# A change to a kernel

A Trainium2 kernel in Tile. Each change is traced through the code before it is run; then its result is given, and at the end why.

## The inputs

From the reference program:

~~~python
D_MODEL = 1024
BATCH = 1
SEQ = 1024
DEPTH = 1
DEC_BATCH = 8
DEC_SEQ = 1
PAST_LEN = 4096
PAGE_SIZE = 128
EXPAND = 2
D_MIX = EXPAND * D_MODEL
C_A = 3 * D_MIX // 8
HD_A = 64
H_A = C_A // HD_A
PATTERNS = ((128, 1), (512, 4), (2048, 16))
MAX_WINDOW = 2048
DIL_BLOCK = 128
C_B = D_MIX // 4
G_B = 8
SGU_CHUNK = 128
C_C = D_MIX - C_A - C_B
K_C = 128
H_C = C_C // K_C
V_C = C_C // H_C
HG_CHUNK = 16
SPLITS = (C_A,) * 4 + (C_B,) * 3 + (C_C,) * 4
N_IN = sum(SPLITS)
EPS = 1e-6
F32 = jnp.float32
kernel_name = 'hybrid_dilated_sgu_hgrn2_step'
_first_inputs = setup_inputs
_narrow_inputs = setup_inputs
_drawn_inputs = setup_inputs
def setup_inputs(seed: int = 0) -> dict:
    key = jax.random.key(seed)
    ks = jax.random.split(key, 18)
    nrm = jax.random.normal
    wbuf = min(MAX_WINDOW, PAST_LEN)
    return {
        'x_prompt': nrm(ks[0], (BATCH, SEQ, D_MODEL), F32),
        'x_sample': nrm(ks[1], (DEC_BATCH, DEC_SEQ, D_MODEL), F32),
        'cache_k': nrm(ks[2], (DEPTH, DEC_BATCH, wbuf, H_A, HD_A), F32),
        'cache_v': nrm(ks[3], (DEPTH, DEC_BATCH, wbuf, H_A, HD_A), F32),
        'state_hgrn': 0.5 * nrm(ks[4], (DEPTH, DEC_BATCH, H_C, K_C, V_C), F32),
        'norm_g': 1.0 + 0.02 * nrm(ks[5], (DEPTH, D_MODEL), F32),
        'w_in': nrm(ks[6], (DEPTH, D_MODEL, N_IN), F32) * D_MODEL ** -0.5,
        'q_norm_g': 1.0 + 0.02 * nrm(ks[7], (DEPTH, C_A), F32),
        'k_norm_g': 1.0 + 0.02 * nrm(ks[8], (DEPTH, C_A), F32),
        'sgu_ln_g': 1.0 + 0.02 * nrm(ks[9], (DEPTH, C_B), F32),
        'sgu_ln_b': 0.02 * nrm(ks[10], (DEPTH, C_B), F32),
        'sgu_w': nrm(ks[11], (DEPTH, G_B, SGU_CHUNK, SGU_CHUNK), F32) * SGU_CHUNK ** -0.5,
        'sgu_b': 0.02 * nrm(ks[12], (DEPTH, G_B, SGU_CHUNK), F32),
        'hgrn_lb_logits': 0.5 * nrm(ks[13], (DEPTH, C_C), F32),
        'hgrn_norm_g': 1.0 + 0.02 * nrm(ks[14], (DEPTH, C_C), F32),
        'w_out': nrm(ks[15], (DEPTH, D_MIX, D_MODEL), F32) * D_MIX ** -0.5,
    }
def setup_inputs(seed=0):
    import zlib
    import numpy as np
    out = dict(_first_inputs(seed))
    spreads = {}
    factors = {}
    for name, (base, spread) in spreads.items():
        noise = np.random.default_rng([zlib.crc32(name.encode()), seed]).standard_normal(out[name].shape)
        drawn = base * np.exp(spread * noise) if base else spread * noise
        out[name] = jnp.asarray(drawn.astype(out[name].dtype))
    for name, factor in factors.items():
        out[name] = (out[name] * factor).astype(out[name].dtype)
    return out
def setup_inputs(seed=0):
    out = dict(_narrow_inputs(seed))
    wider = {'q_norm_g': 12.0,
     'k_norm_g': 3.28,
     'sgu_ln_g': 3.24,
     'sgu_ln_b': 3.06,
     'sgu_b': 11.83,
     'hgrn_norm_g': 8.73}
    for name, times in wider.items():
        mean = out[name].mean()
        out[name] = (mean + times * (out[name] - mean)).astype(out[name].dtype)
    return out
def setup_inputs(seed=0):
    import zlib
    import numpy as np
    out = dict(_drawn_inputs(seed))
    spreads = {}
    factors = {'q_norm_g': 5.29}
    for name, (base, spread) in spreads.items():
        noise = np.random.default_rng([zlib.crc32(name.encode()), seed]).standard_normal(out[name].shape)
        drawn = base * np.exp(spread * noise) if base else spread * noise
        out[name] = jnp.asarray(drawn.astype(out[name].dtype))
    for name, factor in factors.items():
        out[name] = (out[name] * factor).astype(out[name].dtype)
    return out
~~~

## The kernel

This version passes the check below. Parts that the changes do not touch are left out, as marked.

~~~python
from contextlib import ExitStack
import numpy as np
import concourse.bass as bass
import concourse.tile as tile
from concourse import mybir
F32 = mybir.dt.float32
F32R = mybir.dt.float32r
BF16 = mybir.dt.bfloat16
U8 = mybir.dt.uint8
AF = mybir.ActivationFunctionType
ALU = mybir.AluOpType
AX = mybir.AxisListType
PSUM = bass.MemoryType.PSUM
DRAM = bass.MemoryType.DRAM
P = 128
D = 1024
KD = D // P
S = 1024
NT = S // P
NS = 8
L = S + NS
TC = L // 3
NW = 256
HA = 12
E = 64
CB = 512
HC = 6
EPS = 1e-6
WB = 2048
OFF_Q, OFF_K, OFF_V, OFF_AZ = 0, 768, 1536, 2304
OFF_BU, OFF_BV, OFF_BZ = 3072, 3584, 4096
OFF_CQ, OFF_CF, OFF_CI, OFF_CZ = 4608, 5376, 6144, 6912
# ... lines 33 to 39 stand in the diff
    c += ((d >= 0) & (d <= 512) & (d % 4 == 0))
    c += ((d >= 0) & (d <= 2048) & (d % 16 == 0))
    return c.astype(np.float32)
def shape_constants():
    i = np.arange(P)
    o = np.arange(NT)
    c = {}
    c["ident"] = np.eye(P, dtype=np.float32)
    c["cmask"] = _count(P * o[None, :, None] + i[None, None, :] - i[:, None, None])
    cq = _count(P * (NT - 1 - o)[None, :, None] + i[:, None, None] - i[None, None, :])
    c["nmask"] = np.where(cq > 0, 0.0, NEG).astype(np.float32)
    lm = np.zeros((P, len(LEVELS), 64), np.float32)
    for li, h in enumerate(LEVELS):
        t = (2 * h * np.arange(64 // h)[:, None] + h + np.arange(h)[None, :]).reshape(-1)
# ... lines 54 to 68 stand in the diff
    dbg = dbg or {}
    x_p = ins["x_prompt"][0]
    x_s = ins["x_sample"].rearrange("b o d -> (b o) d")
    w_in = ins["w_in"][0].rearrange("(k p) n -> p k n", p=P)
    def mm(out, lhsT, rhs, start, stop):
        nc.tensor.matmul(out, lhsT=lhsT, rhs=rhs, start=start, stop=stop)
    with tc.tile_pool(name="const", bufs=1) as cp, tc.tile_pool(name="sb", bufs=1) as sb, \
            tc.tile_pool(name="ps", bufs=1, space=PSUM) as pm:
        def wk(nm, shape=(P, L), dt=F32):
            return sb.tile(list(shape), dt, tag="wk", name=nm, bufs=N_WK)
        def inp(nm, shape=(P, L), dt=F32):
            return sb.tile(list(shape), dt, tag="in", name=nm, bufs=N_IN_SLOTS)
        def s2(nm, dt=F32, shape=(P, 512)):
# ... lines 82 to 87 stand in the diff
            return pm.tile([P, n], F32, tag=tag, name=nm, bufs=bufs)
        def p_proj(nm):
            return psum("proj", nm, 2)
        def p_tr(nm):
            return psum("tr", nm, 1)
        def p_st(nm):
# ... lines 94 to 101 stand in the diff
        table(EXPLN)
        def rstd(out, ss, scale, tmp):
            n = out.shape[0]
            nc.vector.tensor_scalar(tmp, ss, scale, EPS, ALU.mult, ALU.add)
            nc.scalar.activation(out, tmp, AF.Ln)
            nc.scalar.activation(out, out, AF.Exp, scale=-0.5)
            nc.vector.tensor_tensor(tmp, tmp, out, ALU.mult)
            nc.vector.tensor_tensor(tmp, tmp, out, ALU.mult)
            nc.vector.tensor_scalar(tmp, tmp, -0.5, 1.5, ALU.mult, ALU.add)
            nc.vector.tensor_tensor(out, out, tmp, ALU.mult)
        ident = cp.tile([P, P], F32, name="ident")
        nc.scalar.dma_start(ident, ins["ident"])
        ones = cp.tile([P, P], F32, name="ones")
# ... lines 115 to 119 left out
        ysT = cp.tile([P, 2 * KD, NS], F32, name="ysT")
        y_d = tc.dram_tile([2 * D, S], F32, name="y_scr")
        qkv_d = tc.dram_tile([3, NS, HA * E], F32, name="qkv_scr")
        last_dma = [None]
        def load_w(cols, nm):
            blk = []
            for i in range(KD // 2):
                raw = sb.tile([P, 2, NW], F32, tag="wraw", name=f"wr_{nm}_{i}", bufs=2)
                hi = sb.tile([P, 2, NW], F32R, tag="whi", name=f"wh_{nm}_{i}", bufs=6)
# ... lines 129 to 174 left out
        def proj_nat_s(blk, nm):
# ... lines 176 to 183 left out
            dst = small(f"sd_{nm}", NW, NS, tag="sdst")
# ... lines 185 to 196 left out
        cmask, nmask = (masks[:, i].rearrange("p a b -> p (a b)") for i in range(2))
        nc.gpsimd.dma_start(masks[:, 0], ins["cmask"])
        nc.gpsimd.dma_start(masks[:, 1], ins["nmask"])
        qkg = cp.tile([P, 2, 6], F32, name="qkg")
        nc.scalar.dma_start(qkg[:, 0, :], ins["q_norm_g"][0].rearrange("(a p) -> p a", p=P))
        nc.scalar.dma_start(qkg[:, 1, :], ins["k_norm_g"][0].rearrange("(a p) -> p a", p=P))
# ... lines 203 to 216 stand in the diff
                rstd(ss[:, 8:16], ss[:, 0:8], 1.0 / E, ss[:, 16:24])
                nat = nats[g // 2][:, 2 * (g % 2):2 * (g % 2) + 2, :]
                nc.vector.tensor_tensor(nat.rearrange("p a (b e) -> p (a b) e", e=E),
                                        ps.rearrange("p a (b e) -> p (a b) e", e=E),
                                        ss[:, 8:16, None].to_broadcast([P, 8, E]), ALU.mult)
                ko = small(f"ko{p}_{g}", 2 * P, tag="ko").rearrange("p (a b) -> p a b", a=2)
                nc.gpsimd.tensor_tensor(ko, nat[:, :, P:NW], kg[:, None, :].to_broadcast([P, 2, P]), ALU.mult)
# ... lines 224 to 232 stand in the diff
            V = []
            for j in range(2):
                vh = inp(f"vh{sp}_{j}", (P, NT, VW), F32R)
                vl = inp(f"vl{sp}_{j}", (P, NT, P), F32R)
                nc.gpsimd.memset(vh.rearrange("p t (h e) -> p t h e", h=2)[:, :, :, E].bitcast(F32), 1.0)
                V.append((vh, vl))
            for g in range(4):
# ... lines 240 to 246 stand in the diff
                for j in range(2):
                    vh, vl = V[j]
                    t2 = slice(2 * g, 2 * g + 2)
                    hi = vh[:, t2, :].rearrange("p a (h e) -> p a h e", h=2)[:, :, :, 0:E]
                    src = vr[:, :, j * P:(j + 1) * P].rearrange("p a (h e) -> p a h e", h=2)
                    nc.vector.tensor_copy(hi, src)
                    nc.gpsimd.tensor_tensor(vl[:, t2, :].rearrange("p a (h e) -> p a h e", h=2), src,
# ... lines 254 to 259 stand in the diff
            Z = [inp(f"az{sp}_{j}") for j in range(2)]
            for j in range(2):
                for c in range(3):
                    ps = p_proj(f"paz{sp}_{j}_{c}")
                    proj_T(blk, j * P, c, ps[:, :TC])
                    nc.scalar.copy(Z[j][:, c * TC:(c + 1) * TC], ps[:, :TC])
# ... lines 266 to 274 left out
        def qk_layout(p, nats):
            T = {(n, h): wk(f"{n}{p}_{h}", (P if n in ("KK", "QQ") else E + 1, S), F32R)
# ... lines 277 to 280 left out
            for w in (1, 0):
                for half in range(2):
# ... lines 283 to 285 left out
                    cs = slice(half * 512, half * 512 + 512)
                    for h in range(2):
# ... lines 288 to 292 left out
                        dst = a[o, cs] if w else T["Q1", h][0:E, cs]
                        nc.vector.scalar_tensor_tensor(dst, ps[r, :], g, a[r, cs].bitcast(F32), ALU.mult, ALU.subtract)
                        cp_dst = T["K1", h][0:E, cs] if w else a[o, cs]
                        nc.sync.dma_start(cp_dst.bitcast(F32), a[r, cs].bitcast(F32))
            return [[T[n, h] for n in ("KK", "QQ", "K1", "Q1")] for h in range(2)]
        def attn_head(p, h, tiles, V, z):
# ... lines 299 to 317 stand in the diff
                pv = p_pv(f"pv{p}_{h}_{qc}")
                nk = 4 * qc + 4
                for kb in range(nk):
                    q0 = max(kb, 4 * qc)
                    n = (4 * qc + 4 - q0) * P
                    qsl = slice(q0 * P, q0 * P + n)
                    nm = f"{p}_{h}_{qc}_{kb}"
                    st = p_st(f"st{nm}")
# ... lines 326 to 333 left out
                    nc.scalar.copy(phi[:, :n], e[:, :n])
                    nc.gpsimd.tensor_tensor(plo[:, :n], e[:, :n], phi[:, :n].bitcast(F32), ALU.subtract)
                    v1 = vh[:, kb, h * (E + 1):(h + 1) * (E + 1)]
                    c0 = (q0 - 4 * qc) * P
                    mm(pv[0:E + 1, c0:], v1, phi[:, :n], kb == 0, False)
                    mm(pv[0:E, c0:], vl[:, kb, h * E:(h + 1) * E], phi[:, :n], False, False)
# ... lines 340 to 353 stand in the diff
                attn_head(p, h, tiles[h], V, z)
            nc.sync.dma_start(y_d[p * P:(p + 1) * P, :], z[:, :S])
        def attention():
            for sp in range(3):
                n0 = qk_proj(2 * sp, blk_first if sp == 0 else None)
                V = v_proj(sp)
# ... lines 360 to 363 left out
        U32 = mybir.dt.uint32
        osT = cp.tile([P, HC, NS], F32, name="osT")
        zsT = cp.tile([P, HC, NS], F32, name="zsT")
        lmask = cp.tile([P, len(LEVELS), 64], BF16, name="lmask")
# ... lines 368 to 373 left out
        nc.scalar.dma_start(lg, ins["hgrn_lb_logits"][0].rearrange("(h v) -> v h", v=P))
        nc.vector.tensor_tensor(lb, lg, lg, ALU.subtract)
        nc.scalar.activation(lb, lb, AF.Exp)
        nc.vector.reciprocal(lb1, lb)
        nc.vector.tensor_tensor(lb, lb, lb1, ALU.mult)
        nc.vector.tensor_tensor(lb, lb, lb, ALU.subtract)
# ... lines 380 to 386 stand in the diff
        st_in = ins["state_hgrn"][0].rearrange("b h k v -> h k b v")
        st_new = outs["o_hs"][0].rearrange("b h k v -> h k b v")
        def c_proj_qf(h):
            blk = load_w([(OFF_CQ + h * P, P), (OFF_CF + h * P, P)], f"cqf{h}")
            f, q, kk = inp(f"f{h}"), inp(f"q{h}"), inp(f"k{h}")
            for j, dst in ((1, f), (0, q)):
                for c in range(3):
# ... lines 394 to 400 stand in the diff
                nc.scalar.activation(sg, q, AF.Sigmoid)
                table(EXPLN)
            nc.vector.tensor_tensor(q, q, sg, ALU.mult)
            nc.vector.tensor_scalar(kk, kk, lb1[:, h:h + 1], None, ALU.mult)
            nc.vector.tensor_scalar(f, f, lb1[:, h:h + 1], lb[:, h:h + 1], ALU.mult, ALU.add)
            return q, f, kk
        def c_proj_i(hp):
            blk = load_w([(OFF_CI + hp * NW, NW)], f"ci{hp}")
            V = [inp(f"V{hp}_{j}", (P, NT, P)) for j in range(2)]
# ... lines 410 to 415 left out
            st = proj_nat_s(blk, f"ci{hp}")
# ... lines 417 to 429 left out
        def halves(x, w, b=slice(0, S)):
            return x[:, b].rearrange("p (n two h) -> p n two h", two=2, h=w)
        def c_head(h, q, f, kk, V, z):
# ... lines 433 to 447 left out
            S0 = None
            for half in range(2):
                b = slice(half * 512, half * 512 + 512)
                T = []
                for li, w in enumerate(LEVELS):
                    t = s2(f"T{h}_{half}_{li}")
                    tv = halves(t, w, slice(0, 512))
# ... lines 455 to 463 left out
                    else:
                        fv = halves(f, w, b)
                        nc.gpsimd.tensor_copy(tv[:, :, 0, :], kv[:, :, 0, :])
                        nc.vector.tensor_tensor(tv[:, :, 1, :], fv[:, :, 1, :], qv[:, :, 1, :], ALU.mult)
                    T.append(t)
                pk = p_tr(f"pk{h}_{half}")
                for c in range(4):
                    cs = slice(half * 512 + c * P, half * 512 + (c + 1) * P)
                    nc.tensor.transpose(pk[:, c * P:(c + 1) * P], ki[:, cs], ident)
# ... lines 473 to 517 stand in the diff
                mm(pn, ones, sq, True, True)
                nc.scalar.activation(sq, pn, AF.Ln, scale=1.0 / P, bias=eps)
                nc.scalar.activation(sq, sq, AF.Exp, scale=-0.5)
                nc.vector.scalar_tensor_tensor(sq, po, gn[:, h:h + 1], sq, ALU.mult, ALU.mult)
                nc.gpsimd.tensor_tensor(z[:, b], z[:, b], sq, ALU.mult)
            nc.sync.dma_start(st_out[:, h, :], S0)
            nc.sync.dma_start(y_d[1280 + h * P:1280 + (h + 1) * P, :], z[:, :S])
        def c_step(h, q, f, kk, st):
# ... lines 526 to 529 left out
            ss = wk(f"ss{h}", (P, NS, P))
# ... lines 531 to 535 left out
            pd = p_tr(f"pd{h}")
            for b_ in range(NS):
                mm(pd[:, b_:b_ + 1], ss[:, b_, :], q[:, S + b_:S + b_ + 1], True, True)
            nc.scalar.copy(osT[:, h, :], pd[:, 0:NS])
        def hgrn():
            for hp in range(3):
                V, st = c_proj_i(hp)
                a = c_proj_qf(2 * hp)
# ... lines 544 to 552 stand in the diff
            pn = p_tr("pns")
            mm(pn[:, :n], ones, sq, True, True)
            nc.scalar.activation(sq, pn[:, :n], AF.Ln, scale=1.0 / P, bias=eps)
            nc.scalar.activation(sq, sq, AF.Exp, scale=-0.5)
            nc.vector.tensor_tensor(osT, osT, sq.rearrange("p (h b) -> p h b", b=NS), ALU.mult)
# ... lines 558 to 564 stand in the diff
            wt_hi, wt_lo = wk("wt_hi", (P, 8, P), F32R), wk("wt_lo", (P, 8, P), F32R)
            for j in range(2):
                ps = p_tr(f"wtp{j}").rearrange("p (a b) -> p a b", a=4)
                for i in range(4):
                    nc.tensor.transpose(ps[:, i, :], wn[:, 4 * j + i, :], ident)
# ... lines 570 to 630 left out
            U = []
            for j in range(2):
                U += [inp(f"u{j}_{i}") for i in range(2)]
                for nm, off in (("bz", OFF_BZ), ("bu", OFF_BU)):
                    blk = load_w([(off + j * NW, NW)], f"{nm}{j}")
                    for i in range(2):
                        for c in range(3):
                            ps = p_proj(f"p{nm}{j}_{i}_{c}")
                            proj_T(blk, i * P, c, ps[:, :TC])
                            us = U[2 * j + i][:, c * TC:(c + 1) * TC]
# ... lines 641 to 646 left out
                for i in range(2):
                    ct = 2 * j + i
                    u = U[ct]
                    for c2 in range(4):
                        ps = p_st(f"mx{ct}_{c2}").rearrange("p (a b) -> p a b", a=2)
                        for k in range(2):
                            cs = slice(ct * P, (ct + 1) * P)
# ... lines 654 to 658 left out
                        for hf in range(2):
                            r = slice(hf * E, (hf + 1) * E)
                            nc.vector.tensor_tensor(tb[r], ps[r, :, hf * P:(hf + 1) * P],
                                                    bT[r, ct:ct + 1, :].to_broadcast([E, 2, P]), ALU.add)
                        us = u[:, c2 * 256:(c2 + 1) * 256]
# ... lines 664 to 796 stand in the diff
                        nc.sync.dma_start(xr, x_p[ts_, cs])
                        K = []
# ... lines 799 to 811 stand in the diff
                            K += [(yh[:, i, :], yl[:, i, :]) for i in range(4)]
                        for k in range(KO):
                            hi, lo = W[k]
                            mm(ps[:, :NW], K[k][0], hi, k == 0, False)
                            mm(ps[:, :NW], K[k][0], lo, False, False)
# ... lines 817 to 819 left out
                    else:
# ... lines 821 to 826 left out
                        for k in range(KO):
                            hi, lo = W[k]
                            kk = order[k]
# ... lines 830 to 835 left out
                        nc.scalar.copy(xq, ps[32:32 + NS, :NW])
                        nc.vector.tensor_tensor(xq, xq, ps[0:NS, :NW], ALU.add)
                        nc.vector.tensor_tensor(xr, xr, xq, ALU.add)
                        nc.sync.dma_start(y_s[:, cs], xr)
        if "A" in parts:
# ... lines 841 to 851 stand in the diff
        "sgu_ln_g", "sgu_ln_b", "sgu_w", "sgu_b", "hgrn_lb_logits", "hgrn_norm_g", "w_out"]
_OUTS = [("o_yp", (1, 1024, 1024)), ("o_ys", (8, 1, 1024)), ("o_kp", (1, 1, 1024, 12, 64)),
         ("o_vp", (1, 1, 1024, 12, 64)), ("o_ks", (1, 8, 1, 12, 64)), ("o_vs", (1, 8, 1, 12, 64)),
         ("o_sgu", (1, 8, 1, 512)), ("o_hp", (1, 1, 6, 128, 128)), ("o_hs", (1, 8, 6, 128, 128))]
def kernel(**inputs):
# ... lines 857 to 862 left out
    ins = {n: nc.dram_tensor(f"in_{n}_dram", a.shape, mybir.dt.from_np(a.dtype), kind="ExternalInput").ap()
           for n, a in data.items()}
    outs = {n: nc.dram_tensor(f"out_{n}_dram", s, F32, kind="ExternalOutput").ap() for n, s in _OUTS}
# ... lines 866 to 869 left out
~~~

## The check

Each version is built for the chip and then run in the instruction-level simulator with its race detector on. The run must end, and the outputs must be finite and agree with the reference within bounds. A version can fail by a data race, a semaphore race, a deadlock, NaN or inf, wrong values, a read of memory that it has not written, or a refusal by the build. The simulator fills memory that was never written with NaN and refuses most reads of bytes that still belong to an earlier tile. Tile gives a tile its slot at its first write; tiles of one tag take their slots in the order in which the code first writes them, while other ready work may be reordered; a deadlock over slots is found when the kernel is built.

## Change 1, to the kernel above

~~~diff
--- before.py
+++ after.py
@@ -33,7 +33,7 @@
 LEVELS = (64, 32, 16, 8, 4, 2, 1)
 NEG = -3.0e38
 BIG = 3.0e38
-N_WK, N_IN_SLOTS, N_S2, N_S2B = 8, 9, 9, 3
+N_WK, N_IN_SLOTS, N_S2, N_S2B = 8, 8, 8, 3
 def _count(d):
     d = np.asarray(d)
     c = ((d >= 0) & (d <= 128)).astype(np.float32)
@@ -54,15 +54,11 @@
         lm[:, li, :] = (i[:, None] // (2 * h) == t[None, :] // (2 * h)) & (i[:, None] % (2 * h) < h)
     c["lmask"] = lm
     c["triu"] = (i[None, :] >= i[:, None]).astype(np.float32)
-    j = np.arange(16)[:, None]
-    back = np.concatenate([2048 - (1920 + j * 8 + np.arange(8)), 2048 - (1536 + 4 * (j * 6 + np.arange(6))),
-                           2048 - 16 * (j * 6 + np.arange(6)), np.zeros((16, 1), int)], 1)
+    back = np.stack([P - i, 512 - 4 * i, WB - 16 * i], 1)
     cnt = _count(back)
-    cnt[1:, 20] = 0
-    c["dcnt"] = np.tile(cnt, (NS, 1))
-    c["dneg"] = np.where(c["dcnt"][:, 20:21] > 0, 0.0, NEG).astype(np.float32)
-    c["dsel"] = np.repeat(np.eye(NS, dtype=np.float32), 16, 1)
-    c["dind"] = c["dsel"].T
+    cnt[96:, 1:] = 0
+    cnt[96, 1] = 3
+    c["dcnt"] = cnt
     return {k: np.ascontiguousarray(v) for k, v in c.items()}
 def hybrid_step(tc, ins, outs, parts=("A", "D", "B", "C", "O"), dbg=None):
     nc = tc.nc
@@ -82,6 +78,8 @@
             return sb.tile(list(shape), dt, tag="s2", name=nm, bufs=N_S2)
         def s2b(nm, dt=F32, shape=(P, 512)):
             return sb.tile(list(shape), dt, tag="s2b", name=nm, bufs=N_S2B)
+        def pq(nm, shape=(P, 512)):
+            return sb.tile(list(shape), F32, tag="pq", name=nm, bufs=4)
         def small(nm, n, p=P, dt=F32, bufs=2, tag=None):
             return sb.tile([p, n], dt, tag=tag or f"sm{n}", name=nm, bufs=bufs)
         def psum(tag, nm, bufs, n=512):
@@ -94,8 +92,10 @@
             return psum("st", nm, 2)
         def p_pv(nm):
             return psum("pv", nm, 1)
+        def p_dk(nm):
+            return psum("tr", nm, 1)
         def p_big(nm):
-            return psum("big", nm, 1, 1024)
+            return psum("big", nm, 2)
         def table(name):
             tc.keep_in_program_order(nc.scalar.preload_act_table_set(name))
         EXPLN = "natural_log_exp_and_others"
@@ -203,14 +203,14 @@
         nc.vector.tensor_scalar_mul(qkg[:, 0, :], qkg[:, 0, :], E ** -0.5)
         def qk_proj(p, blk=None):
             blk = blk or load_w([(OFF_Q + p * P, P), (OFF_K + p * P, P)], f"qk{p}")
-            kg = small(f"kg{p}", P, tag="kg")
+            kg = small(f"kg{p}", P, bufs=1, tag="kg")
             nc.scalar.dma_start(kg, ins["k_norm_g"][:, p * P:(p + 1) * P].partition_broadcast(P)[:, 0, :])
             nats = [inp(f"nat{p}_{i}", (P, 4, NW)) for i in range(2)]
             for g in range(4):
                 ps = p_proj(f"pqk{p}_{g}").rearrange("p (a b) -> p a b", a=2)
                 for j in range(2):
                     proj_nat(blk, 2 * g + j, ps[:, j, :])
-                sq = s2b(f"sq{p}_{g}")
+                sq = pq(f"sq{p}_{g}")
                 nc.scalar.activation(sq, ps.rearrange("p a b -> p (a b)"), AF.Square)
                 ss = small(f"ss{p}_{g}", 24)
                 nc.vector.tensor_reduce(ss[:, 0:8], sq.rearrange("p (a e) -> p a e", e=E), AX.X, ALU.add)
@@ -224,9 +224,23 @@
                 nc.sync.dma_start(new_k[2 * g * P:(2 * g + 2) * P, p * P:(p + 1) * P]
                                   .rearrange("(a q) c -> q a c", q=P), ko)
             st = proj_nat_s(blk, f"qk{p}")
+            gs = small(f"gs{p}", 2 * NW, NS, tag="gs", bufs=1)
+            nc.scalar.dma_start(gs[:, 0:P], ins["q_norm_g"][:, p * P:(p + 1) * P].partition_broadcast(NS)[:, 0, :])
+            nc.scalar.dma_start(gs[:, P:NW], ins["k_norm_g"][:, p * P:(p + 1) * P].partition_broadcast(NS)[:, 0, :])
+            nc.vector.tensor_scalar_mul(gs[:, 0:P], gs[:, 0:P], E ** -0.5)
+            nc.scalar.activation(gs[:, NW:], st, AF.Square)
+            ss = small(f"sss{p}", 24)
+            nc.vector.tensor_reduce(ss[0:NS, 0:4], gs[:, NW:].rearrange("p (a e) -> p a e", e=E), AX.X, ALU.add)
+            rstd(ss[0:NS, 8:12], ss[0:NS, 0:4], 1.0 / E, ss[0:NS, 16:20])
+            s3 = st.rearrange("p (a e) -> p a e", e=E)
+            nc.vector.tensor_tensor(s3, s3, ss[0:NS, 8:12, None].to_broadcast([NS, 4, E]), ALU.mult)
+            nc.vector.tensor_tensor(st, st, gs[:, 0:NW], ALU.mult)
             nc.sync.dma_start(qkv_d[0:2, :, p * P:(p + 1) * P].rearrange("a b c -> b a c"),
                               st.rearrange("p (a c) -> p a c", a=2))
+            nc.sync.dma_start(s_out("o_ks")[:, p * P:(p + 1) * P], st[:, P:NW])
             return nats
+        def s_out(n):
+            return outs[n][0, :, 0].rearrange("b h e -> b (h e)")
         VW = 2 * (E + 1)
         def v_proj(sp):
             blk = load_w([(OFF_V + sp * NW, NW)], f"v{sp}")
@@ -240,7 +254,7 @@
                 ps = p_proj(f"pv{sp}_{g}").rearrange("p (a b) -> p a b", a=2)
                 for j in range(2):
                     proj_nat(blk, 2 * g + j, ps[:, j, :])
-                vr = s2b(f"vr{sp}_{g}", shape=(P, 2, NW))
+                vr = pq(f"vr{sp}_{g}", (P, 2, NW))
                 nc.scalar.copy(vr, ps)
                 nc.sync.dma_start(new_v[2 * g * P:(2 * g + 2) * P, sp * NW:(sp + 1) * NW]
                                   .rearrange("(a q) c -> q a c", q=P), vr)
@@ -254,6 +268,7 @@
                                             hi.bitcast(F32), ALU.subtract)
             st = proj_nat_s(blk, f"v{sp}")
             nc.sync.dma_start(qkv_d[2, :, sp * NW:(sp + 1) * NW], st)
+            nc.sync.dma_start(s_out("o_vs")[:, sp * NW:(sp + 1) * NW], st)
             return V
         def az_proj(sp):
             blk = load_w([(OFF_AZ + sp * NW, NW)], f"az{sp}")
@@ -299,19 +314,23 @@
             KK, QQ, K1, Q1 = tiles
             vh, vl = V
             for qc in range(2):
-                M = small(f"M{p}_{h}_{qc}", 4, tag="M")
+                M = small(f"M{p}_{h}_{qc}", 12, tag="M")
                 for b in range(4 * qc, 4 * qc + 4):
                     n = (b + 1) * P
-                    ps = p_big(f"s2_{p}_{h}_{b}")
                     for c in range(0, n, 512):
-                        e = min(n, c + 512)
-                        mm(ps[:, c:e], QQ[:, b * P:(b + 1) * P], KK[:, c:e], True, True)
-                    nc.vector.tensor_tensor_reduce(
-                        out=ps[:, :n], in0=ps[:, :n], in1=nmask[:, S - n:], op0=ALU.add, op1=ALU.max,
-                        scale=1.0, scalar=NEG, accum_out=M[:, b % 4:b % 4 + 1])
+                        w = min(n - c, 512)
+                        ps = p_big(f"s2_{p}_{h}_{b}_{c}")
+                        mm(ps[:, :w], QQ[:, b * P:(b + 1) * P], KK[:, c:c + w], True, True)
+                        m = 2 * (b % 4) + c // 512
+                        nc.vector.tensor_tensor_reduce(
+                            out=ps[:, :w], in0=ps[:, :w], in1=nmask[:, S - n + c:S - n + c + w], op0=ALU.add,
+                            op1=ALU.max, scale=1.0, scalar=NEG, accum_out=M[:, m:m + 1])
+                if qc:
+                    nc.vector.tensor_reduce(M[:, 8:12], M[:, 0:8].rearrange("p (b c) -> p b c", c=2), AX.X, ALU.max)
+                M = M[:, 8:12] if qc else M[:, 0:8:2]
                 pt = p_tr(f"pm{p}_{h}_{qc}")
                 nc.tensor.transpose(pt[0:4, 0:P], M, ident)
-                mr = small(f"mr{p}_{h}_{qc}", P, 4, F32R, tag="mr")
+                mr = small(f"mr{p}_{h}_{qc}", P, 4, F32R, bufs=1, tag="mr")
                 nc.scalar.mul(mr, pt[0:4, 0:P], -1.0)
                 nc.sync.dma_start(Q1[E:E + 1, qc * 512:qc * 512 + 512].bitcast(F32), mr.bitcast(F32))
             for qc in range(2):
@@ -340,14 +359,13 @@
                     mm(pv[0:E + 1, c0:], v1, plo[:, :n], False, kb == nk - 1)
                 r = slice(h * E, (h + 1) * E)
                 cs = slice(qc * 512, qc * 512 + 512)
-                dr = s2b(f"dr{p}_{h}_{qc}", shape=(1, 512))
+                yo, rd, dr = (s2b(f"{n}{p}_{h}_{qc}", shape=sh) for n, sh in (("yo", (P, 512)), ("rd", (P, 512)), ("dr", (1, 512))))
+                nc.scalar.copy(yo[0:E, :], pv[0:E, :])
                 nc.scalar.activation(dr, pv[E:E + 1, :], AF.Ln)
                 nc.scalar.activation(dr, dr, AF.Exp, scale=-1.0)
-                rd = s2b(f"rd{p}_{h}_{qc}")
                 nc.gpsimd.partition_broadcast(rd[0:E, :], dr, channels=E)
-                yo = s2b(f"yo{p}_{h}_{qc}")
-                nc.vector.tensor_tensor(yo[r, :], pv[0:E, :], rd[0:E, :], ALU.mult)
-                nc.vector.tensor_tensor(z[r, cs], z[r, cs], yo[r, :], ALU.mult)
+                nc.vector.tensor_tensor(rd[r, :], yo[0:E, :], rd[0:E, :], ALU.mult)
+                nc.vector.tensor_tensor(z[r, cs], z[r, cs], rd[r, :], ALU.mult)
         def attn_core(p, nats, V, z):
             tiles = qk_layout(p, nats)
             for h in range(2):
@@ -380,7 +398,7 @@
         nc.vector.tensor_scalar(lb1, lb, -1.0, 1.0, ALU.mult, ALU.add)
         At = []
         for i in range(2):
-            a = cp.tile([P, 2, P], F32, name=f"At{i}")
+            a = cp.tile([P, P], F32, name=f"At{i}")
             nc.gpsimd.memset(a, 0.0)
             At.append(a)
         st_out = outs["o_hp"][0, 0].rearrange("h k v -> k h v")
@@ -394,7 +412,7 @@
                     ps = p_proj(f"pc{h}_{j}_{c}")
                     proj_T(blk, j * P, c, ps[:, :TC])
                     nc.scalar.copy(dst[:, c * TC:(c + 1) * TC], ps[:, :TC])
-            sg = wk(f"sg{h}")
+            sg = inp(f"sg{h}")
             with tc.high_priority():
                 nc.scalar.activation(kk, f, AF.Sigmoid, scale=-1.0)
                 nc.scalar.activation(f, f, AF.Sigmoid)
@@ -473,45 +491,36 @@
                 kT = s2b(f"kT{h}_{half}")
                 nc.scalar.copy(kT, pk)
                 po = p_pv(f"po{h}_{half}")
-                for c2 in range(2):
-                    lv = p_big(f"lv{h}_{half}_{c2}").rearrange("p (c n) -> p c n", c=2)
-                    dg = p_st(f"dg{h}_{half}_{c2}")
-                    us = p_st(f"us{h}_{half}_{c2}")
-                    A = At[c2]
-                    for i in range(2):
-                        c = 2 * c2 + i
-                        ls = slice(c * P, (c + 1) * P)
-                        cs = slice(half * 512 + c * P, half * 512 + (c + 1) * P)
-                        for li, w in enumerate(LEVELS):
-                            m = 64 if w == 64 else P
-                            mm(lv[0:m, i, li * 64:(li + 1) * 64], T[li][:, c * P:c * P + m],
-                               halves(T[li], w, ls)[:, :, 1, :], True, True)
-                        mm(dg[:, i * P:(i + 1) * P], kk[:, cs], q[:, cs], True, True)
-                    nc.scalar.copy(A[0:64, :, 64:P], lv[0:64, :, 0:64])
+                for c in range(4):
+                    g = half * 4 + c
+                    ls = slice(c * P, (c + 1) * P)
+                    cs = slice(g * P, (g + 1) * P)
+                    lv = p_big(f"lv{h}_{g}")
+                    for li, w in enumerate(LEVELS):
+                        m = 64 if w == 64 else P
+                        mm(lv[0:m, li * 64:(li + 1) * 64], T[li][:, c * P:c * P + m],
+                           halves(T[li], w, ls)[:, :, 1, :], True, True)
+                    dg = p_st(f"dg{h}_{g}")
+                    mm(dg[:, 0:P], kk[:, cs], q[:, cs], True, True)
+                    mm(dg[:, P:2 * P], kT[:, ls], V[:, g, :], True, True)
+                    A = At[g % 2]
+                    nc.scalar.copy(A[0:64, 64:P], lv[0:64, 0:64])
                     for li, w in enumerate(LEVELS):
                         if w < 64:
-                            n = 64 // w
                             nc.vector.copy_predicated(
-                                A.rearrange("p c (n two h) -> p c n two h", two=2, h=w)[:, :, :, 1, :],
-                                lmask[:, li, :].bitcast(mybir.dt.uint16).rearrange("p (n h) -> p n h", h=w)[:, None].to_broadcast([P, 2, n, w]),
-                                lv[:, :, li * 64:(li + 1) * 64].rearrange("p c (n h) -> p c n h", h=w))
-                    nc.vector.copy_predicated(A, ident.bitcast(U32)[:, None, :].to_broadcast([P, 2, P]),
-                                              dg[:, 0:2 * P].rearrange("p (c s) -> p c s", c=2))
-                    for i in range(2):
-                        c = 2 * c2 + i
-                        g = half * 4 + c
-                        ls = slice(c * P, (c + 1) * P)
-                        cs = slice(g * P, (g + 1) * P)
-                        mm(us[:, i * P:(i + 1) * P], kT[:, ls], V[:, g, :], True, True)
-                        mm(po[:, ls], V[:, g, :], A[:, i, :], True, S0 is None)
-                        if S0 is not None:
-                            mm(po[:, ls], S0, eG[:, cs], False, True)
-                        S1 = small(f"S{h}_{g}", P, tag="S", bufs=3)
-                        if S0 is None:
-                            nc.vector.tensor_copy(S1, us[:, i * P:(i + 1) * P])
-                        else:
-                            nc.vector.scalar_tensor_tensor(S1, S0, eL[:, g:g + 1], us[:, i * P:(i + 1) * P], ALU.mult, ALU.add)
-                        S0 = S1
+                                halves(A, w, slice(0, P))[:, :, 1, :],
+                                lmask[:, li, :].bitcast(mybir.dt.uint16).rearrange("p (n h) -> p n h", h=w),
+                                lv[:, li * 64:(li + 1) * 64].rearrange("p (n h) -> p n h", h=w))
+                    nc.vector.copy_predicated(A, ident.bitcast(U32), dg[:, 0:P])
+                    mm(po[:, ls], V[:, g, :], A, True, S0 is None)
+                    if S0 is not None:
+                        mm(po[:, ls], S0, eG[:, cs], False, True)
+                    S1 = small(f"S{h}_{g}", P, tag="S", bufs=2)
+                    if S0 is None:
+                        nc.vector.tensor_copy(S1, dg[:, P:2 * P])
+                    else:
+                        nc.vector.scalar_tensor_tensor(S1, S0, eL[:, g:g + 1], dg[:, P:2 * P], ALU.mult, ALU.add)
+                    S0 = S1
                 sq = s2b(f"csq{h}_{half}")
                 nc.scalar.activation(sq, po, AF.Square)
                 pn = p_tr(f"pn{h}_{half}")
@@ -544,9 +553,11 @@
                 Z = c_proj_z(hp)
                 c_head(2 * hp, *a, V[0], Z[0])
                 c_step(2 * hp, *a, st)
+                decode(2 * hp)
                 a = c_proj_qf(2 * hp + 1)
                 c_head(2 * hp + 1, *a, V[1], Z[1])
                 c_step(2 * hp + 1, *a, st)
+                decode(2 * hp + 1)
             n = HC * NS
             sq = small("ssq", n, bufs=1)
             nc.scalar.activation(sq, osT.rearrange("p h b -> p (h b)"), AF.Square)
@@ -558,7 +569,7 @@
             nc.vector.tensor_tensor(osT, osT, gn[:, :, None].to_broadcast([P, HC, NS]), ALU.mult)
             nc.vector.tensor_tensor(ysT[:, 10:16, :], osT, zsT, ALU.mult)
         def sgu():
-            triu = small("triu", P, tag="kg")
+            triu = small("triu", P, bufs=1, tag="kg")
             nc.scalar.dma_start(triu, ins["triu"])
             wn = wk("wn", (P, 8, P))
             nc.scalar.dma_start(wn, ins["sgu_w"][0].rearrange("g t s -> t g s"))
@@ -664,133 +675,102 @@
                         nc.gpsimd.tensor_tensor(us, us, tb.rearrange("p a b -> p (a b)"), ALU.mult)
                     nc.vector.tensor_tensor(ysT[:, 6 + ct, :], ysT[:, 6 + ct, :], u[:, S:L], ALU.mult)
             return U
-        CA = HA * E
-        CH = CA // 2
-        HH = HA // 2
-        def decode(after):
-            cns = {}
-            for nm in ("dcnt", "dneg", "dsel", "dind"):
-                cns[nm] = small(nm, ins[nm].shape[1], ins[nm].shape[0], bufs=1, tag=nm)
-                nc.scalar.dma_start(cns[nm], ins[nm])
-            NR = 21
-            rows = [("w", i) for i in range(8)] + [("m", i) for i in range(6)] + [("f", i) for i in range(6)] + [("n", 0)]
-            def load(cache, new, nm, j):
-                hs = slice(j * CH, (j + 1) * CH)
-                for slot, (kind, i) in enumerate(rows):
-                    t = s2(f"{nm}{j}_{slot}", shape=(P, CH))
-                    if kind == "n":
-                        nc.gpsimd.memset(t, 0.0)
-                    with tc.issue_after(after.ins):
-                        for b in range(NS):
-                            dst = t[b * 16:(b + 1) * 16, :]
-                            cb = cache[0, b].rearrange("r h e -> r (h e)")[:, hs]
-                            if kind == "w":
-                                src = cb[1920:2048].rearrange("(j i) c -> j i c", i=8)[:, i, :]
-                            elif kind == "m":
-                                src = cb[1536:1920].rearrange("(j i f) c -> j i f c", i=6, f=4)[:, i, 0, :]
-                            elif kind == "f":
-                                src = cb[0:1536].rearrange("(j i f) c -> j i f c", i=6, f=16)[:, i, 0, :]
-                            else:
-                                dst, src = t[b * 16:b * 16 + 1, :], new[b:b + 1, :]
-                            nc.sync.dma_start(dst, src)
-                    yield slot, t
-            def he(t):
-                return t.rearrange("p (h e) -> p h e", e=E)
-            pt3 = p_tr("pdt")
-            nc.sync.dma_start(outs["o_vs"][0, :, 0].rearrange("b h e -> b (h e)"), qkv_d[2])
-            for j in range(2):
-                hs = slice(j * CH, (j + 1) * CH)
-                x, gx, sq = (s2(f"{n}{j}", shape=(40, CH)) for n in ("dx", "dgx", "dsq"))
-                nc.gpsimd.memset(x, 1.0)
-                nc.gpsimd.memset(gx, 1.0)
-                with tc.issue_after(after.ins):
-                    nc.sync.dma_start(x[0:NS, :], qkv_d[0, :, hs])
-                    nc.sync.dma_start(x[32:32 + NS, :], qkv_d[1, :, hs])
-                    nc.sync.dma_start(gx[0:NS, :], ins["q_norm_g"][:, hs].partition_broadcast(NS)[:, 0, :])
-                    nc.sync.dma_start(gx[32:32 + NS, :], ins["k_norm_g"][:, hs].partition_broadcast(NS)[:, 0, :])
-                nc.vector.tensor_scalar_mul(gx[0:NS, :], gx[0:NS, :], E ** -0.5)
-                sm = small(f"dsm{j}", 3 * HH, 40, bufs=1, tag="dsm")
-                nc.vector.tensor_tensor(sq, x, x, ALU.mult)
-                nc.vector.tensor_reduce(sm[:, 0:HH], he(sq), AX.X, ALU.add)
-                rstd(sm[:, HH:2 * HH], sm[:, 0:HH], 1.0 / E, sm[:, 2 * HH:])
-                nc.vector.tensor_tensor(he(x), he(x), sm[:, HH:2 * HH, None].to_broadcast([40, HH, E]), ALU.mult)
-                nc.vector.tensor_tensor(x, x, gx, ALU.mult)
-                nc.sync.dma_start(outs["o_ks"][0, :, 0].rearrange("b h e -> b (h e)")[:, hs], x[32:32 + NS, :])
-                qb = s2(f"qb{j}", shape=(P, CH))
-                ps = p_st(f"pqb{j}")
-                mm(ps[:, :CH], cns["dsel"], x[0:NS, :], True, True)
-                nc.scalar.copy(qb, ps[:, :CH])
-                sc = small(f"dsc{j}", NR * HH, bufs=1, tag="dsc").rearrange("p (n h) -> p n h", h=HH)
-                for slot, t in load(ins["cache_k"], x[32:32 + NS, :], "dk", j):
-                    nc.gpsimd.tensor_tensor(t, t, qb, ALU.mult)
-                    nc.vector.tensor_reduce(sc[:, slot, :], he(t), AX.X, ALU.add)
-                nc.vector.tensor_scalar(sc[:, NR - 1, :], sc[:, NR - 1, :], cns["dneg"], None, ALU.add)
-                mx = small(f"dmx{j}", HH, bufs=1, tag="dmx")
-                nc.vector.tensor_reduce(mx, sc.rearrange("p n h -> p h n"), AX.X, ALU.max)
-                pt = p_st(f"pmx{j}")
-                nc.tensor.transpose(pt[0:HH, 0:P], mx, ident)
-                mb = small(f"dmb{j}", P + NS, HH, bufs=1, tag="dmb")
-                nc.vector.tensor_reduce(mb[:, P:], pt[0:HH, 0:P].rearrange("p (b j) -> p b j", j=16), AX.X, ALU.max)
-                nc.vector.tensor_copy(mb[:, 0:P].rearrange("p (b j) -> p b j", j=16),
-                                      mb[:, P:, None].to_broadcast([HH, NS, 16]))
-                pt2 = p_st(f"pmb{j}")
-                nc.tensor.transpose(pt2[:, 0:HH], mb[:, 0:P], ident[0:HH, 0:HH])
-                nc.vector.tensor_copy(mx, pt2[:, 0:HH])
-                nc.vector.tensor_tensor(sc, sc, mx[:, None, :].to_broadcast([P, NR, HH]), ALU.subtract)
-                nc.scalar.activation(sc, sc, AF.Exp)
-                nc.vector.tensor_tensor(sc, sc, cns["dcnt"][:, :, None].to_broadcast([P, NR, HH]), ALU.mult)
-                acc = s2(f"dacc{j}", shape=(P, CH + HH))
-                nc.vector.tensor_reduce(acc[:, CH:], sc.rearrange("p n h -> p h n"), AX.X, ALU.add)
-                for slot, t in load(ins["cache_v"], qkv_d[2, :, hs], "dv", j):
-                    dst = acc[:, 0:CH] if slot == 0 else t
-                    nc.gpsimd.tensor_tensor(he(dst), he(t), sc[:, slot, :, None].to_broadcast([P, HH, E]), ALU.mult)
-                    if slot > 0:
-                        nc.vector.tensor_tensor(acc[:, 0:CH], acc[:, 0:CH], t, ALU.add)
-                os_ = s2(f"dos{j}", shape=(NS, CH + HH))
-                po = p_st(f"pdo{j}")
-                mm(po[0:NS, 0:CH + HH], cns["dind"], acc, True, True)
-                nc.scalar.copy(os_, po[0:NS, 0:CH + HH])
-                nc.vector.reciprocal(os_[:, CH:], os_[:, CH:])
-                nc.vector.tensor_tensor(he(os_[:, 0:CH]), he(os_[:, 0:CH]),
-                                        os_[:, CH:, None].to_broadcast([NS, HH, E]), ALU.mult)
-                for i in range(3):
-                    c = (3 * j + i) * NS
-                    nc.tensor.transpose(pt3[:, c:c + NS], os_[:, i * P:(i + 1) * P], ident[0:NS, 0:NS])
-            nc.vector.tensor_tensor(ysT[:, 0:6, :], ysT[:, 0:6, :],
-                                    pt3[:, 0:6 * NS].rearrange("p (c b) -> p c b", b=NS), ALU.mult)
+        cns = {}
+        for nm in ("dcnt",):
+            cns[nm] = cp.tile(list(ins[nm].shape), F32, name=nm)
+            nc.scalar.dma_start(cns[nm], ins[nm])
+        def decode(p):
+            ROWS = ((P, 1920, 1), (96, 1536, 4), (96, 0, 16))
+            ch = slice(p * P, (p + 1) * P)
+            def dk(nm, shape=(P, 4, P)):
+                return sb.tile(list(shape), F32, tag="pq", name=nm, bufs=4)
+            def rows(cache, new, bb, nm):
+                for kind, (n, r0, step) in enumerate(ROWS):
+                    t = dk(f"{nm}{p}_{bb}_{kind}")
+                    src = cache[0].rearrange("b r h e -> r b (h e)")[r0:r0 + n * step, 4 * bb:4 * bb + 4, ch]
+                    nc.sync.dma_start(t[0:n], src[0:n * step:step])
+                    if kind == 1:
+                        nc.sync.dma_start(t[n:n + 1], new[None, 4 * bb:4 * bb + 4, ch])
+                        n += 1
+                    yield kind, n, t
+            sc = small(f"dsc{p}", 48, bufs=1, tag="dsc").rearrange("p (k a) -> p k a", k=3)
+            nc.gpsimd.memset(sc, NEG)
+            for bb in range(2):
+                qr = dk(f"dq{p}_{bb}", (1, 4, P))
+                nc.sync.dma_start(qr, qkv_d[0, None, 4 * bb:4 * bb + 4, ch])
+                qb = dk(f"dqb{p}_{bb}")
+                nc.gpsimd.partition_broadcast(qb.rearrange("p b c -> p (b c)"), qr.rearrange("p b c -> p (b c)"))
+                for kind, n, t in rows(ins["cache_k"], qkv_d[1], bb, "dk"):
+                    nc.gpsimd.tensor_tensor(t[0:n], t[0:n], qb[0:n], ALU.mult)
+                    nc.vector.tensor_reduce(sc[0:n, kind, 8 * bb:8 * bb + 8], t[0:n].rearrange("p b (h e) -> p (b h) e", e=E),
+                                            AX.X, ALU.add)
+            mx = small(f"dmx{p}", 32, bufs=1, tag="dmx")
+            nc.vector.tensor_reduce(mx[:, 0:16], sc.rearrange("p k a -> p a k"), AX.X, ALU.max)
+            pt = p_dk(f"pmx{p}")
+            nc.tensor.transpose(pt[0:16, 0:P], mx[:, 0:16], ident)
+            mb = small(f"dmb{p}", P + 1, 16, bufs=1, tag="dmb")
+            nc.vector.tensor_reduce(mb[:, P:], pt[0:16, 0:P], AX.X, ALU.max)
+            nc.vector.tensor_copy(mb[:, 0:P], mb[:, P:].to_broadcast([16, P]))
+            pt2 = p_dk(f"pmb{p}")
+            nc.tensor.transpose(pt2[:, 0:16], mb[:, 0:P], ident[0:16, 0:16])
+            nc.vector.tensor_tensor(sc, sc, pt2[:, None, 0:16].to_broadcast([P, 3, 16]), ALU.subtract)
+            nc.scalar.activation(sc, sc, AF.Exp)
+            nc.vector.tensor_tensor(sc, sc, cns["dcnt"][:, :, None].to_broadcast([P, 3, 16]), ALU.mult)
+            nc.vector.tensor_reduce(mx[:, 16:32], sc.rearrange("p k a -> p a k"), AX.X, ALU.add)
+            pd = p_dk(f"pdn{p}")
+            mm(pd[:, 0:16], ones, mx[:, 16:32], True, True)
+            nc.vector.reciprocal(mx[:, 16:32], pd[:, 0:16])
+            pa = p_dk(f"pda{p}")
+            for bb in range(2):
+                for kind, n, t in rows(ins["cache_v"], qkv_d[2], bb, "dv"):
+                    tv = t[0:n].rearrange("p b (h e) -> p (b h) e", e=E)
+                    nc.gpsimd.tensor_tensor(tv, tv, sc[0:n, kind, 8 * bb:8 * bb + 8, None].to_broadcast([n, 8, E]), ALU.mult)
+                    if kind == 0:
+                        acc = t
+                    else:
+                        nc.vector.tensor_tensor(acc[0:n], acc[0:n], t[0:n], ALU.add)
+                for b in range(4):
+                    mm(pa[:, 4 * bb + b:4 * bb + b + 1], acc[:, b, :], ones[:, 0:1], True, True)
+            for h in range(2):
+                r = slice(h * E, (h + 1) * E)
+                nc.vector.tensor_tensor(mx[r, 0:NS], pa[r, 0:NS], mx[r, 16 + h:32:2], ALU.mult)
+            nc.vector.tensor_tensor(ysT[:, p, :], ysT[:, p, :], mx[:, 0:NS], ALU.mult)
         def out_proj(U):
             w_o = ins["w_out"][0].rearrange("(k p) n -> p k n", p=P)
             y_p, y_s = outs["o_yp"][0], outs["o_ys"].rearrange("b o d -> (b o) d")
             KO = 2 * KD
             order = [0, 1, 2, 3, 4, 5, 10, 11, 12, 13, 14, 15, 6, 7, 8, 9]
-            YT = {}
+            YT = []
+            yb = [sb.tile([P, 8, 4, P], F32, tag="h", name=f"yb{j}", bufs=4) for j in range(2)]
             for t in range(NT):
                 ts_ = slice(t * P, (t + 1) * P)
-                for nm, r0 in (("A", 0), ("C", 1280)):
-                    if t < 2:
-                        y = inp(f"y{nm}{t}", (P, 6, P))
-                    else:
-                        if nm == "A" and t % 2 == 0:
-                            yb = sb.tile([P, 2, 2, 6, P], F32, tag="h", name=f"yb{t}", bufs=4)
-                        y = yb[:, t % 2, 0 if nm == "A" else 1]
-                    nc.sync.dma_start(y, y_d[r0:r0 + 768, ts_].rearrange("(k p) s -> p k s", p=P))
-                    YT[nm, t] = y
+                for i, parts in enumerate((((0, 0, 4),), ((4, 0, 2), (10, 2, 2)), ((12, 0, 4),))):
+                    j = (3 * t + i - 8) % 16
+                    y = s2(f"y{t}_{i}", shape=(P, 4, P)) if 3 * t + i < 8 else yb[j // 8][:, j % 8]
+                    for ct, o, n in parts:
+                        nc.sync.dma_start(y[:, o:o + n, :], y_d[ct * P:(ct + n) * P, ts_].rearrange("(k p) s -> p k s", p=P))
+                    YT.append(y)
             y2 = sb.tile([P, KO, 40], F32R, tag="hs2", name="y2", bufs=1)
             for nb in range(4):
                 cs = slice(nb * NW, (nb + 1) * NW)
                 W = []
-                for i in range(4):
-                    hi, lo = wk(f"woh{nb}_{i}", (P, 4, NW), F32R), wk(f"wol{nb}_{i}", (P, 4, NW), F32R)
-                    for j in range(2):
-                        raw = sb.tile([P, 2, NW], F32, tag="wraw", name=f"wor{nb}_{i}_{j}", bufs=2)
-                        k0 = order[4 * i + 2 * j]
-                        nc.sync.dma_start(raw, w_o[:, k0:k0 + 2, cs])
-                        nc.scalar.copy(hi[:, 2 * j:2 * j + 2, :], raw)
-                        nc.gpsimd.tensor_tensor(lo[:, 2 * j:2 * j + 2, :], raw,
-                                                hi[:, 2 * j:2 * j + 2, :].bitcast(F32), ALU.subtract)
-                    W += [(hi[:, j, :], lo[:, j, :]) for j in range(4)]
+                if nb % 2:
+                    wh, wl = (sb.tile([P, KO, NW], F32R, tag="h", name=f"wo{n}{nb}", bufs=4) for n in "hl")
+                for i in range(8):
+                    if nb % 2:
+                        hi, lo = wh[:, 2 * i:2 * i + 2, :], wl[:, 2 * i:2 * i + 2, :]
+                    else:
+                        if i % 2 == 0:
+                            wh, wl = (wk(f"wo{n}{nb}_{i}", (P, 4, NW), F32R) for n in "hl")
+                        hi, lo = (w[:, 2 * (i % 2):2 * (i % 2) + 2, :] for w in (wh, wl))
+                    raw = sb.tile([P, 2, NW], F32, tag="wraw", name=f"wor{nb}_{i}", bufs=2)
+                    k0 = order[2 * i]
+                    nc.sync.dma_start(raw, w_o[:, k0:k0 + 2, cs])
+                    nc.scalar.copy(hi, raw)
+                    nc.gpsimd.tensor_tensor(lo, raw, hi.bitcast(F32), ALU.subtract)
+                    W += [(hi[:, j, :], lo[:, j, :]) for j in range(2)]
                 for t in range(NT + 1):
-                    ps = p_proj(f"po{nb}_{t}") if t % 2 else p_st(f"po{nb}_{t}")
+                    ps = p_proj(f"po{nb}_{t}")
                     if t < NT:
                         ts_ = slice(t * P, (t + 1) * P)
                         xr = small(f"xr{nb}_{t}", NW, tag="ko")
@@ -799,13 +779,10 @@
                         for piece in range(4):
                             yh = sb.tile([P, 4, P], F32R, tag="whi", name=f"yh{nb}_{t}_{piece}", bufs=6)
                             yl = sb.tile([P, 4, P], F32R, tag="wlo", name=f"yl{nb}_{t}_{piece}", bufs=6)
-                            k = 4 * piece
                             if piece == 3:
                                 src = [(slice(i, i + 1), U[i][:, None, ts_]) for i in range(4)]
-                            elif piece == 1:
-                                src = [(slice(0, 2), YT["A", t][:, 4:6, :]), (slice(2, 4), YT["C", t][:, 0:2, :])]
                             else:
-                                src = [(slice(0, 4), YT["A", t][:, 0:4, :] if piece == 0 else YT["C", t][:, 2:6, :])]
+                                src = [(slice(0, 4), YT[3 * t + piece])]
                             for sl, y in src:
                                 nc.scalar.copy(yh[:, sl, :], y)
                                 nc.vector.tensor_tensor(yl[:, sl, :], y, yh[:, sl, :].bitcast(F32), ALU.subtract)
@@ -841,11 +818,8 @@
             attention()
         if "C" in parts:
             hgrn()
-            after = last_dma[0]
         if "B" in parts:
             U = sgu()
-        if "D" in parts:
-            decode(after)
         if "O" in parts:
             out_proj(U)
 _INS = ["x_prompt", "x_sample", "cache_k", "cache_v", "state_hgrn", "norm_g", "w_in", "q_norm_g", "k_norm_g",
~~~

### Trace

1. The diff in order.
- Constants: "in" slots 9 to 8, "s2" slots 9 to 8. `dcnt` becomes [128, 3]; `dneg`, `dsel`, `dind` go.
- Pools: new tag "pq" (4 slots of 2 KiB), `p_dk` on tag "tr", `p_big` from one two-bank tile to two one-bank tiles.
- `qk_proj`: `kg` one slot, `sq` on "pq", new sample norm through `gs` and `sss`, `o_ks` written. `v_proj`: `vr` on "pq", `o_vs` written.
- `attn_head`: maxima per 512 columns in `M` of 12, `mr` one slot, `yo`/`rd`/`dr` reordered.
- `c_proj_qf`: `sg` moves to "in". `c_head`: one chunk at a time, `At` [P, P], "S" two slots.
- `decode(p)` is rewritten per head pair and called in `hgrn`. `triu` one slot.
- `out_proj`: Y in "s2" and "h", odd `nb` weights in "h", PSUM from `p_proj` only.

2. Does `dcnt` fit the rows loaded? Cache row r lies 2048 - r back. Kind 0 reads row 1920+i, distance 128-i, `P - i`. Kind 1 reads 1536+4i, distance 512-4i, i to 95 (132). Kind 2 reads 16i, distance 2048-16i, i to 95 (528). These are all distances above 0 with a nonzero count, once each. `cnt[96:, 1:] = 0` then `cnt[96, 1] = 3` gives distance 0 its three patterns, and the new row lands at `t[n:n+1]` with n = 96. Correct.

3. PSUM banks: proj 2, tr 1, st 2, pv 1, big 2, total 8, the limit. `lv` uses 7*64 = 448 columns and `dg` 256, each inside its bank.

4. The sample norm: `st` is [8, 256], q then k. `gs` is [8, 512]: gains in 0:256, squares in 256:512. Four group sums of 64 enter `rstd`, the q gain carries `E ** -0.5`, and `st` is scaled before the DMAs to `qkv_d[0:2]` and `o_ks`. `decode` then takes q and k without a second norm. `s_out` is defined after `qk_proj` but before `attention()` runs. `ss` rows 0:8 are written before they are read. Closed.

5. `M`: qc = 0, b = 0..3, n = 128..512, one piece each, columns 0, 2, 4, 6; `M[:, 0:8:2]` takes just those. qc = 1, b = 4, n = 640: pieces 0 (w 512) and 512 (w 128), columns 0 and 1; b = 7 fills 6 and 7. All eight are written before the reduce into 8:12. The mask slice `S - n + c` is the old offset moved by c. A piece wholly masked gives about -3e38, finite, and the other piece wins.

6. `yo`, `rd`, `dr`: first writes are `yo`, `dr`, `rd` on three slots. Is `rd[r, :]` for h = 1 legal? Both inputs start at partition 0 and the output at 64; the VectorE hang rule in the Trainium skill concerns two SBUF inputs starting in different quadrants, and these start alike. The product into z has both inputs at r. The next `yo` waits only for that product. Closed.

7. `c_head`: each level's `lv[0:m, ...]` is written before its read; w = 64 reads only 64 partitions. `halves(A, w, ...)[:, :, 1, :]`, mask and data all have shape [P, 64/w, w]. `dg[:, P:2P]` starts after `dg[:, 0:P]` is complete; the Trainium skill's PSUM page says `first_mm` clears bits, not data, so the first half stays. For `po`, the two matmuls of one `ls` precede the next start. "S" with two slots: S(g) takes S(g-2), whose last readers, the `po` matmul and update of chunk g-1, come earlier in code. Closed.

8. "in" slots. In hgrn: V 2, f/q/kk 3, sg 1, Z 2 is 8. The second head needs V 1, Z 1, f/q/kk 3, sg 1, which is 6, with the first triple released after `c_step`. In attention: nats 2, V 4, Z 2 is 8; the second nats pair would make 10, above even the old 9, so it must already have waited for the first. Any further "in" tile in the omitted lines of `az_proj` or `c_head` cannot be checked.

9. "s2": T holds 7 of 8 per half; `out_proj` holds exactly 8 (3t+i = 0..7). Omitted lines 455 to 463 could hold another; not visible.

10. `decode` slots. bb = 0: `qr`, `qb`, t0, t1 fill "pq"; t2 takes `qr`, whose broadcast precedes. bb = 1 takes released tiles. In the value loop `acc`, t1, t2 plus the next `acc` make 4; `acc` ends at its four matmuls. On "tr", `pt`, `pt2`, `pd`, `pa` are each read out before the next first write. No cycle.

11. `decode` contents. `sc` is filled with NEG, then rows 0:128, 0:97, 0:96 are written, so unread rows are defined. -3e38 minus a score stays below FLT_MAX in size; Exp gives 0. Column a = 2B + h: `mx[r, 16 + h:32:2]` picks B = 0..7. `ones` sums partitions into every row, so the reciprocal is per column. `acc` is kind 0's tile, 128 rows all written, kinds 1 and 2 added at 0:97 and 0:96. `pa` column 4bb+b gets the channel sums; separate starts on separate columns do not erase data. GpSimd touches only SBUF here; each VectorE operation has at most one PSUM input. `ysT[:, p, :]` is multiplied after `attention()`; its first write lies in omitted lines, and the old `decode` read it also after attention. `partition_broadcast` of `qb` gives no `channels`; its default is builder behaviour, not visible.

12. Can Exp in `decode` meet the sigmoid table? By the Trainium skill's ScalarE page a load is put before every activation that needs one; in the code `table(EXPLN)` closes the sigmoid section, and c_head's Exp stands behind it too.

13. `out_proj`: pieces carry tiles 0-3; 4, 5, 10, 11; 12-15, which is `order[0:12]`. `YT[3 * t + piece]` matches. j runs 0..15 for 3t+i = 8..23. "h": yb0, yb1, then wh1, wl1; wh3, wl3 reuse the latter pair after nb = 1. "wk": nb = 0 takes 8, nb = 2 waits for its release. `W` gets 16 entries in `order`. The loop name `parts` is local to `out_proj`.

14. Space: "pq" +8192, `gs` +2048; "s2" -2048, "in" at least -4128, `At` -1024, `kg`, `mr`, `S` -512 each, the old decode constants roughly -1000. Near zero. `yb` and `wh` need 16384 bytes in "h" where the old `yb` needed 12288; the projection's own "h" tile is omitted, so the total cannot be formed.

15. No printed line gives a fault. The riskiest new access is the "pq" and "tr" reuse inside `decode`, closed by every tile's last reader preceding the next first write, and by `nc.gpsimd.memset(sc, NEG)` for unwritten rows. Remaining risk is slot counts and space in omitted lines. The forecast is a pass.

Verdict before the run: it passes the check (chance of passing: 77 in 100).

### Result

The version passed the check.

## Why change 1 passed

A near version deadlocked:

~~~text
DeadlockException: Deadlock detected!
Tile y2_2_13352 (needed by I-13353, InstDMACopy from kernel.py::751) is waiting for a slot of tag 's2' of pool 'sb' (bufs=8); all of that tag's slots are held by y0_0_13333, y0_1_13335, y0_2_13338, y1_0_13340, y1_1_13342, y1_2_13345, y2_0_13347, y2_1_13349.
Tile xr0_4_13716 (needed by I-13717, InstDMACopy from kernel.py::777) is waiting for a slot of tag 'ko' of pool 'sb' (bufs=2); all of that tag's slots are held by xr0_2_13566, xr0_3_13641.
[cut]
~~~

From that version to this one:

~~~diff
--- before.py
+++ after.py
@@ -746,6 +746,6 @@
                 ts_ = slice(t * P, (t + 1) * P)
                 for i, parts in enumerate((((0, 0, 4),), ((4, 0, 2), (10, 2, 2)), ((12, 0, 4),))):
-                    j = 3 * (t - 3) + i
-                    y = s2(f"y{t}_{i}", shape=(P, 4, P)) if t < 3 else yb[j // 8][:, j % 8]
+                    j = (3 * t + i - 8) % 16
+                    y = s2(f"y{t}_{i}", shape=(P, 4, P)) if 3 * t + i < 8 else yb[j // 8][:, j % 8]
                     for ct, o, n in parts:
                         nc.sync.dma_start(y[:, o:o + n, :], y_d[ct * P:(ct + n) * P, ts_].rearrange("(k p) s -> p k s", p=P))
~~~

The place that could most easily have broken is the Y tiles in `out_proj`. Each is copied into `yh` and `yl` in every one of the four `nb` passes, so no slot that one of them holds is free before the last pass. The "s2" tag has 8 slots (`N_S2` is 8; the message prints bufs=8).

This version tests `3 * t + i < 8`, so y0_0 to y2_1 take exactly 8 slots. The other 16, numbers 8 to 23, go to `yb` with `j = (3 * t + i - 8) % 16`, that is 0 to 15, which fills two `yb` tiles of 8 pieces.

The near version tested `t < 3`, which asks for 9. Its ninth, y2_2, is the tile that the message names as waiting, with y0_0 to y2_1 holding all 8 slots. Pass 0 needs `YT[3 * t + piece]` for t = 2, piece 2, which is y2_2, while y0_0 is not released before pass 3. That closes the cycle. The wait of xr0_4 for "ko", held by xr0_2 and xr0_3, is likely a consequence of the same stall.

The rule, a tile's slot stays held until its last reader, is in line with the message; the counts come from the code. The near build gave no program.

On a chip. No chip run of this version is shown, and a pass in the simulator leaves that open.

The trace in hindsight. The forecast was right. Step 13 decided it with "j runs 0..15 for 3t+i = 8..23", together with step 9's "exactly 8".

Step 14 has a false figure: "the old decode constants roughly -1000". `dcnt`, `dneg`, `dsel` and `dind` took 96 + 32 + 512 + 32 = 672 bytes a partition, each padded to a multiple of 32; all the small decode tags went from 1856 to 896, a net fall of 960.

Step 6 is loose: "The next `yo` waits only for that product" follows the product into z, which does not read `yo`. The last reader of `yo` is the product into `rd[r, :]`.

Steps 8, 9, 11, 12 and 14 lean on left-out lines or a builder default. For this build and run, the pass settles the doubts over "in" and "s2" slots, the space and the default of `partition_broadcast`. Step 15 named "pq" and "tr" reuse as riskiest; the near run points to "s2".

To carry over. When tiles of one tag are all read again in every pass of an outer loop, count how many the guard sends to that tag against its slots, and check that the remaining index covers the other buffer exactly.
